# A change to a kernel

A Trainium2 kernel in raw Bass. Each change is traced through the code before it is run; then its result is given, and at the end why.

## The inputs

From the reference program:

~~~python
D_MODEL = 1024
BATCH = 1
SEQ = 512
DEPTH = 1
MIX_WIDTH = D_MODEL
POOL_WIDTH = D_MODEL // 4
POOL_WINDOWS = (2, 4, 8, 16)
POOL_GROUP = POOL_WIDTH // len(POOL_WINDOWS)
HEAD_DIM = 64
ATTN_WIDTH = MIX_WIDTH - POOL_WIDTH
N_HEADS = ATTN_WIDTH // HEAD_DIM
DILATED_CONFIGS = ((128, 1), (512, 4), (2048, 16))
BLOCK = 128
ROPE_THETA = 10000.0
IN_WIDTH = POOL_WIDTH + 3 * ATTN_WIDTH
_FF_RAW = -(-8 * D_MODEL // 3)
D_FF = ((_FF_RAW + 255) // 256) * 256
EPS = 1e-6
DEPTH_2 = 2
CHUNK = 64
N_MIXERS = 2
RET_HEADS = 4
RET_QK_DIM = 256
RET_V_DIM = 512
RET_IN = 2 * RET_HEADS * RET_QK_DIM + 2 * RET_HEADS * RET_V_DIM
SB_HEADS = 16
SB_HEAD_DIM = D_MODEL // SB_HEADS
SB_QBLOCK = 128
FFN_HIDDEN = -(-(8 * D_MODEL) // (3 * 256)) * 256
N_RET = (DEPTH_2 + 1) // 2
N_SB = DEPTH_2 // 2
_drawn_inputs = setup_inputs
def setup_inputs(seed=0):
    out = dict(first_inputs(seed))
    for name, value in second_inputs(seed + 1).items():
        if name != "x":
            out[name + "_2"] = value
    return out
def setup_inputs(seed=0):
    import zlib
    import numpy as np
    out = dict(_drawn_inputs(seed))
    spreads = {}
    factors = {'mix_norm_2': 3.348,
     'ffn_norm_2': 4.622,
     'ret_out_norm_2': 7.667,
     'sb_q_norm_2': 99.496,
     'sb_k_norm_2': 99.315}
    for name, (base, spread) in spreads.items():
        noise = np.random.default_rng([zlib.crc32(name.encode()), seed]).standard_normal(out[name].shape)
        drawn = base * np.exp(spread * noise) if base else spread * noise
        out[name] = __import__('jax').numpy.asarray(drawn.astype(out[name].dtype))
    for name, factor in factors.items():
        out[name] = (out[name] * factor).astype(out[name].dtype)
    return out
~~~

## The kernel

This version passes the check below. Parts that the changes do not touch are left out, as marked.

~~~python
from contextlib import ExitStack
import numpy as np
import concourse.bass as bass
from concourse import mybir
P = 128
T = 512
D = 1024
DC = D // P
FF = 2816
FC = FF // P
HALF = FC // 2
SEVEN = (10, 12, 12)
# ... lines 13 to 60 left out
class Unit:
    def __init__(self, first, i=0, step=0):
        assert step % 2 == 0
        self.s = first % 2
        self.m = i * (step // 2) + first // 2 if step else first // 2
        self.first = first
    def __add__(self, n):
        u = Unit(self.first + n)
        u.m = self.m + ((self.first + n) // 2 - self.first // 2)
        return u
    @property
    def index(self):
        return self.m * 2 + self.s
class Steps:
    def __init__(self, eng, sem):
        self.eng, self.sem, self.base, self.n, self.start = eng, sem, 0, 0, 0
    def at(self, index, per, but=0):
# ... lines 78 to 85 left out
    def wait(self, back=0):
        self.eng.wait_ge(self.sem, self.base + self.n - back)
def build(nc, ins, out_t):
    ctx = ExitStack()
    with ctx:
# ... lines 91 to 94 left out
        def sem(name):
            return ctx.enter_context(nc.semaphore(name))
# ... lines 97 to 119 left out
        TH, _, SH7, SL7, _, HD, _, S3, TL, R = scratch([
            ("TH", [P, 16, T // 2], F32R), ("PHASE_SEVEN", [P, 16]), ("SH7", [P, 28, P], F32R), ("SL7", [P, 28, P], F32R),
            ("PAST_SL7", [P, 112]), ("HD", [P, FC, T]),
            ("G1_SG_U1", [P, 3 * T]), ("S3", [P, 4, P]), ("TL", [P, 16, T // 2], F32R), ("R", [P, DC, P])])
        TB22, _, SUMS7, _, _, _, TSUM = scratch([
            ("TB22", [P, 4, T // 2]), ("UP_TO_SL7", [P, 6 * T + 16 + 28 * P]), ("SUMS7", [P, 28, P]), ("UP_TO_HD", [P, 112]),
            ("HD_TILES", [P, FC * T]), ("G1_TO_S3", [P, 4 * T]), ("TSUM", [P, 16, T // 2])])
# ... lines 127 to 138 left out
        def place(u, chunks=DC):
            if isinstance(u.m, int) and u.index in OWN:
                return OWN[u.index]
            if isinstance(u.m, int) and u.index == 4:
                return RAW7[:], WH[0][:, 0:DC, :], WL[0][:, 0:DC, :]
            return tuple(t[u.s][:, 0:chunks, :] for t in (RAW, WH, WL))
        def back(u):
            return BACK.get(u.index, 2) if isinstance(u.m, int) else 2
# ... lines 147 to 167 left out
        (M3H, M3L, QT3, KT3, VN3, QS, SQH, SQL, RQ, STAY, BETA, ONES, PT3, HEADMEAN, HEADMEAN32, RAW4, WH4, WL4, LEFT) = scratch([
            ("M3H", [P, DC, T], F32R), ("M3L", [P, DC, T], F32R), ("QT3", [P, 2, T]), ("KT3", [P, 2, T]),
            ("VN3", [P, 2, TB, P]), ("QS", [P, 2, T]), ("SQH", [P, T], F32R), ("SQL", [P, T], F32R),
            ("RQ", [P, 2, T]), ("STAY", [P, 2, WIDE]), ("BETA", [P, 2, WIDE]), ("ONES", [P, WIDE]), ("PT3", [P, 2, WIDE]),
# ... lines 172 to 185 left out
        B = [ctx.enter_context(nc.psum_tensor(f"B{n}", [P, T], F32)) for n in range(8)]
# ... lines 187 to 232 left out
        t_input = sem("seven_input_sum")
        t_input_hi = sem("seven_input_sum_hi")
        t_input_lo = sem("seven_input_sum_lo")
# ... lines 236 to 259 left out
        def split_hi(act, u, chunks):
            if not chunks:
                return
            raw, wh, _ = place(u, chunks)
            act.wait_ge(s_raw[u.s], u.m * 16 + 16)
            if isinstance(u.m, int) and u.index in OWN:
                act.wait_ge(s_unit, OWN_FREE[u.index])
            elif not (isinstance(u.m, int) and u.index < 2):
                act.wait_ge(s_hi_used, u.index + 1 - back(u))
            if isinstance(u.m, int) and u.index == 4:
                act.wait_ge(s_lo, 3)
            act.copy(wh, raw).then_inc(s_hi, 1)
        def use_unit(pe, u, bank, chunks, xh, xl, k0=0, start=True, stop=True, before=None):
# ... lines 273 to 278 left out
        def high_part(pe, u, bank, chunks, xh, xl, k0=0, start=True, halfway=None, at=DC // 2):
# ... lines 280 to 287 left out
        def low_part(pe, u, bank, chunks, xh, k0=0, stop=True):
# ... lines 289 to 294 left out
        def start_unit(pe, u, bank, chunks, xh, xl, before, k0=0, start=True):
# ... lines 296 to 306 left out
        def some_chunks(pe, u, bank, which, xh, xl, before, weights=None):
            wh, wl = weights or (WH[u.s], WL[u.s])
            if 0 in which:
                pe.wait_ge(s_hi, u.index + 1)
                pe.wait_ge(s_lo, u.index + 1)
            for c in which:
# ... lines 313 to 316 left out
        def finish_unit(pe, u, bank, chunks, xh, xl, before, k0=0, stop=True, weights=None):
# ... lines 318 to 326 left out
        T1, T2, T3, T4 = (slice(4 * n, 4 * n + 4) for n in range(4))
# ... lines 328 to 391 left out
        b_hm = sem("b_head_means_rounded")
        b_ones = sem("b_row_ends_ready")
        b_mask = sem("b_mask_landed")
        b_qs = sem("b_qk_scaled")
        b_sq = sem("b_qk_squared")
        b_sqh = sem("b_squares_hi")
        b_sql = sem("b_squares_lo")
        b_mean = sem("b_qk_mean")
        b_rq = sem("b_qk_rnorm")
        b_qk = sem("b_qk_ready")
        b_vs = sem("b_v_scaled")
        b_vt = sem("b_v_turned")
        b_v = sem("b_v_ready")
        b_z = sem("b_z_ready")
        b_masked = sem("b_z_masked")
        b_stay = sem("b_stay_ready")
        b_beta = sem("b_beta_ready")
# ... lines 409 to 416 stand in the diff
        ROW_ENDS = (511, 895, 1023, 1279)
        Z_ORDER = ((0, 3, 2, 0), (1, 3, 5, 0), (0, 1, 4, 0), (1, 2, 6, 0), (0, 2, 3, 0), (1, 1, 4, 256), (0, 0, 3, 384),
                   (1, 0, 6, 384))
        def z_pieces(h):
            return ((0, B[(2, 5)[h]][:]), (1024, B[4][:, 256 * h:256 * h + 256]), (512, B[(3, 6)[h]][:]))
        @block.sync
        def _(sp):
            def load_unit(u, source, chunks):
                if isinstance(u.m, int) and (u.index in OWN or u.index in BACK):
                    sp.wait_ge(s_raw[u.s], u.m * 16)
                if not (isinstance(u.m, int) and (u.index < 2 or u.index in OWN)):
                    sp.wait_ge(s_lo, u.index + 1 - back(u))
                sp.dma_start(place(u, chunks)[0], source).then_inc(s_raw[u.s], 16)
            at = {False: 0, True: 0}
            first = 0
            for count, chunks, large in STRETCHES:
                stream = ins["w_large" if large else "w_small"].rearrange("u p (c n) -> u p c n", c=chunks)
# ... lines 434 to 490 left out
        def _(pool):
            def split_lo(u, chunks):
                raw, wh, wl = place(u, chunks)
                pool.wait_ge(s_hi, u.index + 1)
                if not (isinstance(u.m, int) and (u.index < 2 or u.index in OWN)):
# ... lines 496 to 548 left out
        def _(pe):
# ... lines 550 to 558 left out
            def ready_h(which):
                return lambda k: pe.wait_ge(s_h, 8 * which + k + 1)
# ... lines 561 to 610 left out
            def first_units_after_post(u0, which, n, mean):
                units = [(B[bank], *place(Unit(u0 + k))[1:]) for k, bank in enumerate((2, 3, 4))]
# ... lines 613 to 626 left out
                for c in range(DC - 2):
                    chunk(c, SECOND if c < BY_HALVES else slice(0, T), lambda: pe.wait_ge(s_h_hi, 8 * which + c + 1),
                          lambda: pe.wait_ge(s_h, 8 * which + c + 1))
                pe.wait_ge(s_h_hi, 8 * which + DC - 1)
                for bank, wh, _ in units:
                    pe.matmul(bank[:], wh[:, DC - 2, :], HH[:, DC - 2, :], start=False, stop=False)
                pe.wait_ge(s_h, 8 * which + DC - 1)
                for bank, wh, _ in units:
                    pe.matmul(bank[:], wh[:, DC - 2, :], HL[:, DC - 2, :], start=False, stop=False)
                pe.wait_ge(s_h, 8 * which + DC)
# ... lines 637 to 642 left out
            def ffn(f, u0, before, n=None):
                PRO, NS, NC, c0, g0 = OPENING[f], SEVEN[f], CLASSIC[f], CLASSIC_BASE[f], SEVEN_BASE[f]
                def pair(i, before=None):
                    if before is None:
                        pe.wait_ge(s_gate, i + c0)
                    use_unit(pe, Unit(u0, i, 2), B[0][:], DC, HH, HL, before=before)
                    if before is not None and n is not None:
                        mean_of_sum(n)
                    if before is None:
                        pe.wait_ge(s_up, i + c0)
                    use_unit(pe, Unit(u0 + 1, i, 2), B[1][:], DC, HH, HL)
# ... lines 654 to 670 left out
                else:
                    pair(0, before)
# ... lines 673 to 678 left out
                def product(form, xh, xl, rows, cols, bank, done=None, start=False):
                    for c in range(4):
                        wh, wl = SH7[:, form.start + c, :], SL7[:, form.start + c, :]
# ... lines 682 to 691 left out
                def third_and_fourth(c, g):
# ... lines 693 to 698 left out
                    product(Q4, TH, TL, T4, every, c_, t_late)
                def bank_free(c, pair):
                    pe.wait_ge((s_gate, s_up)[c % 2], pair + c0)
                def seven(c, i=None):
# ... lines 703 to 706 left out
                    pair = PRO + c // 2 if i is None else i + (PRO + c // 2)
# ... lines 708 to 717 left out
                    product(Q7, TH, TL, T3, every, c_, t_product, start=True)
                    bank_free(c, pair)
# ... lines 720 to 724 left out
                    product(Q6, TH, TL, T2, every, a, t_product)
# ... lines 726 to 803 left out
            def some_out(b, which):
                if 0 in which:
# ... lines 806 to 809 left out
                some_chunks(pe, Unit(U_OUT1 + b), B[b][:], which, M1H, M1L, ready_m1)
# ... lines 811 to 816 left out
            def attn_stage(j, a):
                u = None if j is None else Unit(U_ATTN + 3 * j)
                first = j == 0
                first_a = a == 0
                ap = None if a is None else a % 2
                def scores():
                    pe.wait_ge(a_qk, a * 2 + 2)
                    if not first_a:
# ... lines 825 to 881 left out
                if a is not None:
                    if not first_a:
# ... lines 884 to 939 left out
            def head_mean(h):
                if isinstance(h, int):
# ... lines 942 to 947 left out
            def ret_head(h, first):
# ... lines 949 to 1075 left out
                for d, bank in enumerate(SUM_BANKS):
# ... lines 1077 to 1094 left out
            def some_out(b, which):
                if 0 in which:
# ... lines 1097 to 1100 left out
                some_chunks(pe, Unit(U_OUT3 + b), B[b][:], which, M3H, M3L, ready_m3)
            def third_hi(which):
                for c in which:
# ... lines 1104 to 1109 left out
            def third_lo(which):
                pe.wait_ge(s_lo, U_LAST + 1)
                for c in which:
# ... lines 1113 to 1115 left out
            def stick_stage(j, jp, a, ap):
                u = None if j is None else Unit(U_SB + 3 * jp, j[1], 6)
                jj = None if j is None else j[0]
                first = isinstance(jj, int) and jj == 0
                first_a = isinstance(a, int) and a == 0
                def z(order):
                    pe.wait_ge(b_qk, jj * 2 + 2)
                    if a is not None:
                        pe.wait_ge(b_pt_dve, a * 4 + 4)
                        pe.wait_ge(b_pt_act, a * 2 + 2)
# ... lines 1126 to 1132 left out
                def turn(h):
# ... lines 1134 to 1136 left out
                    if j is None and h == 1:
                        full, rest = 6, 3
                        pe.wait_ge(b_pt_dve, a * 4 + 2)
                        pe.wait_ge(b_pt_act, a * 2 + 1)
                    elif h == 1:
                        pe.wait_ge(b_pt_dve, a * 4 + 3)
                    else:
                        pe.wait_ge(b_beta, a * 6 + 5)
                    for blocks in (((0, full, 0),), ((1, rest, 0), (3, rest, 384)), ((2, 4, 256 * h),)):
# ... lines 1146 to 1150 left out
                        mm.then_inc(b_turned, 1)
                def values():
                    pe.wait_ge(b_pt_dve, a * 4 + 4)
                    pe.wait_ge(b_pt_act, a * 2 + 2)
# ... lines 1155 to 1158 left out
                    for sb_ in range(TB):
                        w = t_width(sb_)
                        for h in range(2):
                            mm = pe.matmul(B[7][64 * h:64 * h + 64, P * sb_:T], VN3[:, ap, sb_, 64 * h:64 * h + 64],
                                           PT3[:, h, T_AT[sb_]:T_AT[sb_] + w], start=(sb_ == 0),
# ... lines 1164 to 1231 left out
        def _(act):
            EPSC = GAINS[:, G_EPS:G_EPS + 1]
            def square(n, c, b, src):
                if not (n == 0 and isinstance(c, int) and c < 2):
# ... lines 1236 to 1239 left out
            def sum_hi(n):
                act.wait_ge(s_sq_used, 8 * n + 8)
                act.copy(ACCH[:], ACC[:]).then_inc(s_sum_hi, 1)
# ... lines 1243 to 1247 left out
            def input_block(f):
                g_ffn = (G_FFN1, G_FFN2, G_FFN3)[f]
                for c in range(4):
                    act.activation(TB22[:, c, :], X[:, 4 + c, SECOND], ACT.Copy,
                                   scale=gain(g_ffn, 4 + c)).then_inc(t_b22, 1)
            def ffn(f, u0, chunks_after):
                g_ffn = (G_FFN1, G_FFN2, G_FFN3)[f]
                PRO, NS, NC, c0, group0 = OPENING[f], SEVEN[f], CLASSIC[f], CLASSIC_BASE[f], SEVEN_BASE[f]
                def silu(i):
                    act.wait_ge(s_gate, i + (c0 + 1))
                    act.activation(SG[:], G1[:], ACT.Silu).then_inc(s_silu, 1)
                def pair(i, chunks, splits=None, between=None):
                    first, second = (Unit(u0 + 2, i, 2), Unit(u0 + 3, i, 2)) if splits is None else splits
                    if first is not None:
                        split_hi(act, first, chunks)
                    silu(i)
                    if between is not None:
# ... lines 1265 to 1274 stand in the diff
                def load(c, g):
                    act.dma_start(LANDED_1, blocks[g * 2 + 2 * group0]).then_inc(t_landed_1, 16)
                    act.dma_start(LANDED_2[c % 2], blocks[g * 2 + (2 * group0 + 1)]).then_inc(t_landed_2, 16)
                def weight_hi(form, src):
                    act.copy(SH7[:, form, :], src).then_inc(t_hi, 1)
                def summed(g, n):
                    act.wait_ge(t_sum, g * 4 + (4 * group0 + n))
                def singles_hi(g):
                    act.wait_ge(t_landed_1, g * 16 + 16 * (group0 + 1))
                    weight_hi(Q12, LANDED_1)
                def sum_7_hi(g):
                    summed(g, 1)
                    weight_hi(Q7, SUMS7[:, Q7, :])
                def sum_6_hi(g):
                    summed(g, 2)
                    weight_hi(Q6, S6)
# ... lines 1291 to 1304 left out
                def seven(c, i=None, produce=True):
# ... lines 1306 to 1315 left out
                    act.copy(HD[:, g, FIRST], b).then_inc(t_second, 1)
# ... lines 1317 to 1331 left out
                    split_hi(act, Unit(u0 + 2 * PRO + c + 2) if i is None else Unit(u0 + 2 * PRO + c + 2, i, 2), DC)
# ... lines 1333 to 1335 left out
                    act.copy(CW, a).then_inc(t_kept, 1)
# ... lines 1337 to 1339 left out
                        act.wait_ge(t_hidden, g + group0)
                    act.copy(US[:, SECOND], c_).then_inc(t_seventh, 1)
                def hidden_hi(t):
                    if t < NS:
                        act.wait_ge(t_hidden, group0 + t + 1)
                    else:
                        act.wait_ge(s_hidden, c0 + t - NS + 1)
                    act.copy(MH[:, t, :], HD[:, t, :]).then_inc(s_m_hi, 1)
                def some_hidden(tiles):
                    for t in tiles:
                        hidden_hi(t)
                act.preload_act_table(ACT.Silu)
                def first_weights():
                    sum_7_hi(0)
                    sum_6_hi(0)
                if f == 0:
                    pair(0, DC, (None, None))
# ... lines 1357 to 1363 stand in the diff
                    singles_hi(0)
                    split_hi(act, Unit(u0 + 10), DC)
                    first_weights()
                    silu(4)
                    split_hi(act, Unit(u0 + 11), DC)
# ... lines 1369 to 1378 stand in the diff
                    silu(2)
                    split_hi(act, Unit(u0 + 7), DC)
                loops = (NS - 2) // 2
                seven(0)
                with act.Fori(0, loops) as i:
                    seven(1, i)
                    seven(2, i)
                for c in range(2 * loops + 1, NS):
                    seven(c, produce=c < NS - 1)
                end = Unit(u0 + 2 * NC)
                if NS % 2:
                    silu(NC - 2)
                    split_hi(act, Unit(u0 + 2 * NC - 1), DC)
                gate_scaled(NS - 1)
                group_silu(NS - 1)
                act.wait_ge(t_late, 2 * (group0 + NS))
                some_hidden(range(0, 4))
                split_hi(act, end, chunks_after)
# ... lines 1397 to 1399 left out
                split_hi(act, end + 1, chunks_after)
                some_hidden(range(14, FC))
            def outputs(o, n, u0, per, chunks, chunks_after, gain_next=None, begun=False):
                def two(i, after, begun=False, ahead=False):
                    for b in range(2):
# ... lines 1405 to 1412 left out
                        for q in splits:
                            split_hi(act, Unit(u0 + per * b + q + 2, i, 2 * per),
# ... lines 1415 to 1427 left out
            def outputs_post(o, n, u0, per, chunks, gain_post, ahead, behind):
# ... lines 1429 to 1433 left out
                def two(i):
                    for b in range(2):
                        for q in range(per):
                            split_hi(act, Unit(u0 + per * b + q + 2, i, 2 * per), chunks)
# ... lines 1438 to 1443 left out
                for u in ahead:
                    split_hi(act, Unit(u), HALF if u < u0 + DC * per and per == 2 else DC)
                take_square(DC - 2, 0, Unit(u0 + 7 * per - 1))
                for u in behind:
                    split_hi(act, Unit(u), DC)
                take(DC - 2, 0)
            def after_post(t, n, last, updated, banks, means, gain_post, g, split=None):
# ... lines 1451 to 1477 left out
                for c in range(DC):
# ... lines 1479 to 1481 left out
                    if split is not None and c in (4, 6):
                        split_hi(act, split + (c - 4) // 2, DC)
# ... lines 1484 to 1493 left out
            for c in range(DC):
                act.wait_ge(s_x_in[c], 16)
                input_hi(c, G_MIX1)
                if c == 1:
                    act.wait_ge(s_first, 16)
                    act.copy(WH[0][:, 0:4, :], RAW[0][:, 0:4, :]).then_inc(s_first_hi, 1)
                if c == 3:
                    act.wait_ge(s_raw[0], 16)
                    act.copy(WH[0][:, 4:DC, :], RAW[0][:, 4:DC, :]).then_inc(s_hi, 1)
            act.wait_ge(s_second, 16)
            split_hi(act, Unit(1), DC)
            for c in range(DC):
                act.activation(SQ4[:, c, :], X[:, c, :], ACT.Square).then_inc(s_squared, 1)
            split_hi(act, Unit(2), DC)
            split_hi(act, Unit(3), DC)
            act.wait_ge(s_const, 16 * N_CONST)
            act.copy(MEANR[:], MEAN[:]).then_inc(s_mean_r, 1)
            root(0)
            def pool_scale(t):
# ... lines 1513 to 1518 left out
                act.copy(M1H[:, t, :], YT[:]).then_inc(s_m_hi, 1)
            def attn_stage(j, a):
                u = None if j is None else Unit(U_ATTN + 3 * j)
                first_a = a == 0
                ap = None if a is None else a % 2
                def mixed_hi(a):
                    act.wait_ge(a_pv, a + 1)
                    act.copy(M1H[:, a + POOL_TILES, :], B[7][:]).then_inc(s_m_hi, 1)
# ... lines 1527 to 1533 left out
                def swap_halves(n):
                    act.wait_ge(a_cos, j * 2 + n + 1)
                    for q in range(4):
                        o = q ^ 1
                        act.copy(QC[32 * o:32 * o + 32, n, :], B[n][32 * q:32 * q + 32, :]).then_inc(a_swapped, 1)
                def copy_probs(h):
                    hd = a * 2 + h
                    act.wait_ge(a_turned, hd * 3 + 2)
                    if not first_a:
                        act.wait_ge(a_pv, a)
                    act.copy(PT[:, h, 512:1024], B[(3, 6)[h]][:]).then_inc(a_pt_act, 1)
                def copy_v():
                    act.wait_ge(a_vt, a + 1)
                    act.copy(VN1[:, ap, :, :], B[1][:].rearrange("p (t d) -> p t d", t=TB)).then_inc(a_v, 1)
# ... lines 1548 to 1550 left out
                if j is not None:
                    split_hi(act, u + 2, DC)
# ... lines 1553 to 1556 left out
                if a is not None and not first_a:
                    mixed_hi(a - 1)
                if j is not None:
                    split_hi(act, u + 3, DC)
# ... lines 1561 to 1563 left out
                if j is not None:
                    split_hi(act, u + 4, DC)
# ... lines 1566 to 1577 left out
            split_hi(act, Unit(U_FFN1 + 3), DC)
            split_hi(act, Unit(U_FFN1 + 4), DC)
            sum_hi(2)
            input_block(0)
            split_hi(act, Unit(U_FFN1 + 5), DC)
# ... lines 1583 to 1588 left out
            split_hi(act, Unit(U_RET + 4), DC)
            split_hi(act, Unit(U_RET + 5), DC)
            sum_hi(4)
            root(4)
            def ret_tail(h, splits, after_first=None):
                if not isinstance(h, int):
                    act.wait_ge(r_acc, h * 3 + 3)
                    act.copy(ACCH[:], ACC[:]).then_inc(r_sum_hi, 1)
# ... lines 1597 to 1601 left out
                for d in range(RET_VT):
                    if d in (0, 2) and splits is not None:
                        split_hi(act, splits + d // 2, DC)
                    if d == 1 and after_first is not None:
                        split_hi(act, after_first, DC)
                    act.wait_ge(r_p, h * RET_VT + d + 1)
                    act.copy(M2H[:, h * RET_VT + d, :], O2[:, d, :]).then_inc(s_m_hi, 1)
            def ret_head(h):
                first = isinstance(h, int) and h == 0
# ... lines 1611 to 1614 left out
                def qk_hi(n):
                    for c, (hi, x) in enumerate(((QH, QT2), (KH, KT2))[n] for _ in range(RET_QT)):
                        act.wait_ge(r_qk, h * 4 + 2 * n + c + 1)
                        act.copy(hi[:, c, :], x[:, c, :]).then_inc(r_qk_hi, 1)
                def weighted_hi():
                    act.wait_ge(r_w, h * TB + 4)
                    act.copy(SH[:], SC2[:]).then_inc(r_w_hi, 1)
                def take_values(d, bank):
                    act.wait_ge(r_pv, h * RET_VT + d + 1)
                    act.copy(O2[:, d, :], B[bank][:]).then_inc(r_oc, 1)
                    if d >= 2:
                        act.wait_ge(r_acc, h * 3 + d - 1)
                    elif not (isinstance(h, int) and h == 0):
# ... lines 1628 to 1637 left out
                for n in range(6 if first else 4, 7):
                    split_hi(act, unit(n), DC)
                if first:
                    act.wait_ge(r_turned, 1)
                    act.copy(RBT[:], B[7][:].rearrange("p (t d) -> p t d", t=TB)[:, :, 0:1]).then_inc(r_rbt, 1)
# ... lines 1643 to 1646 left out
                for n in range(7, 9):
                    split_hi(act, unit(n), DC)
                qk_hi(0)
                for n in range(9, 11):
                    split_hi(act, unit(n), DC)
                qk_hi(1)
                split_hi(act, unit(11), DC)
                silu(0)
                weighted_hi()
                split_hi(act, unit(12), DC)
                silu(1)
                split_hi(act, unit(13), DC)
                silu(2)
                silu(3)
                for d, bank in enumerate(SUM_BANKS):
                    take_values(d, bank)
            ret_head(0)
            with act.Fori(1, RET_H) as h:
                ret_head(h)
# ... lines 1666 to 1671 stand in the diff
            act.dma_start(HEADMEAN32[:], ins["headmean"]).then_inc(b_tab, 16)
            sum_hi(6)
            root(6)
            act.wait_ge(b_tab, 16)
            act.copy(HEADMEAN[:], HEADMEAN32[:]).then_inc(b_hm, 1)
            act.wait_ge(s_rb, 7)
            act.dma_start(MASK, ins["mask"]).then_inc(b_mask, 16)
            def stick_stage(j, jp, a, ap):
                u = None if j is None else Unit(U_SB + 3 * jp, j[1], 6)
                jj = None if j is None else j[0]
                first = isinstance(jj, int) and jj == 0
                first_a = isinstance(a, int) and a == 0
                def stay(h):
                    for (at, z), masked in zip(z_pieces(h), ((1, 3, 4), (2, 3, 5))[h]):
                        act.wait_ge(b_masked, a * 5 + masked)
                        if not first_a:
                            act.wait_ge(b_left, a * 2 + h - 1)
                        w = z.shape[-1]
                        act.activation(STAY[:, h, at:at + w], z, ACT.Sigmoid, scale=-0.125).then_inc(b_stay, 1)
                def beta(h):
                    if not first_a:
                        act.wait_ge(b_turned, a * 6 + 3 * h - 3)
# ... lines 1694 to 1696 left out
                def copy_turned():
                    hd = a * 2 + 1
                    if not first_a:
                        act.wait_ge(b_pv, a)
                    act.wait_ge(b_turned, hd * 3 + 1)
                    act.copy(PT3[:, 1, 0:512], B[5][:]).then_inc(b_pt_act, 1)
                    act.wait_ge(b_turned, hd * 3 + 3)
                    act.copy(PT3[:, 1, 1024:1280], B[4][:, 256:512]).then_inc(b_pt_act, 1)
                def last_turned(h):
                    act.wait_ge(b_pv, a)
                    act.wait_ge(b_turned, (a * 2 + h) * 3 + 3)
                    act.copy(PT3[:, h, 1024:1280], B[4][:, 256 * h:256 * h + 256]).then_inc(b_pt_act, 1)
                def squares(n):
# ... lines 1710 to 1716 left out
                    act.copy(SQH[:], SQ3[:]).then_inc(b_sqh, 1)
                def mixed_hi(a):
                    act.wait_ge(b_pv, a + 1)
                    act.copy(M3H[:, a, :], B[7][:]).then_inc(s_m_hi, 1)
                def copy_v(a, ap):
                    act.wait_ge(b_vt, a + 1)
                    act.copy(VN3[:, ap, :, :], B[0][:].rearrange("p (t d) -> p t d", t=TB)).then_inc(b_v, 1)
                if a is not None:
                    if not first_a:
                        act.preload_act_table(ACT.Sigmoid)
                    stay(0)
                    if not first_a:
                        copy_v(a, ap)
                    beta(0)
                    stay(1)
                    if not first_a:
                        mixed_hi(a - 1)
                    beta(1)
                if j is not None:
# ... lines 1736 to 1741 stand in the diff
                    rn(0, jj, first)
                    if a is not None:
                        copy_turned()
                    rn(1, jj, first)
                    split_hi(act, u + 4, DC)
                    if a is None:
                        act.preload_act_table(ACT.Sigmoid)
                        copy_v(jj, jp)
                else:
                    last_turned(0)
                    last_turned(1)
                    mixed_hi(a)
            def last_hi():
                act.wait_ge(s_raw[0], Unit(U_LAST).m * 16 + 16)
                act.copy(WH4[:], RAW4[:]).then_inc(s_hi, 1)
            def rn(n, jj, first):
                act.wait_ge(b_mean, jj * 2 + n + 1)
                if not first:
                    act.wait_ge(b_qk, jj * 2 + n - 1)
                act.activation(RQ[:, n, :], B[(7, 1)[n]][:], ACT.Ln, bias=EPSC).then_inc(s_act, 1)
                act.wait_ge(s_act, jj * 2 + n + 1)
                act.activation(RQ[:, n, :], RQ[:, n, :], ACT.Exp, scale=-0.5).then_inc(b_rq, 1)
            stick_stage((0, 0), 0, None, None)
            stick_stage((1, 0), 1, 0, 0)
            with act.Fori(0, PAIRS3 // 2 - 1) as i:
                stick_stage((i * 2 + 2, i + 1), 0, i * 2 + 1, 1)
                stick_stage((i * 2 + 3, i + 1), 1, i * 2 + 2, 0)
            last_hi()
# ... lines 1770 to 1775 stand in the diff
            act.wait_ge(e_taken, 1)
            act.dma_start(out_t[:, DC - 1, FIRST], X[:, DC - 1, FIRST]).then_inc(s_out, 16)
        @block.vector
        def _(dve):
            steps = Steps(dve, s_dve)
            def zero_sum(n):
                dve.memset(ACC[:], 0.0).then_inc(s_zeroed, 1)
            def add_square(n, c, b):
                dve.wait_ge(s_squared, c + (8 * n + 1))
                dve.wait_ge(s_zeroed, SUMS[n])
                if not (n == 0 and isinstance(c, int) and c == 0):
                    dve.wait_ge(s_sq_used, c + 8 * n)
                dve.tensor_tensor(ACC[:], ACC[:], SQ[b][:], ALU.add).then_inc(s_sq_used, 1)
            def input_lo(which, c, g):
                dve.wait_ge(s_h_hi, c + (8 * which + 1))
                dve.scalar_tensor_tensor(out=HL[:, c, :], in0=X[:, c, :], scalar=gain(g, c),
                                         in1=HH[:, c, :].bitcast(F32), op0=ALU.mult,
                                         op1=ALU.subtract).then_inc(s_h, 1)
            def rnorm(n):
                dve.wait_ge(s_rb, n + 1)
            def ffn(f, u0, banks=()):
# ... lines 1797 to 1808 left out
                def pair(i, gate, up):
                    gate_scaled(i, gate)
                    up_and_hidden(i, up)
                d1, t2, t3, t4 = (TSUM[:, form, :] for form in (T1, T2, T3, T4))
                def difference():
                    dve.tensor_tensor(d1, X[:, 0:4, SECOND], X[:, 0:4, FIRST], ALU.subtract).then_inc(t_difference, 1)
                def input_sum_3():
                    for c in range(4):
                        dve.wait_ge(t_b22, 4 * f + c + 1)
                        dve.scalar_tensor_tensor(out=t3[:, c, :], in0=X[:, c, SECOND], scalar=gain(g_ffn, c),
                                                 in1=TB22[:, c, :], op0=ALU.mult,
                                                 op1=ALU.subtract).then_inc(t_input, 1)
                def input_sums_2():
                    dve.wait_ge(t_difference, f + 1)
                    for c in range(4):
                        dve.scalar_tensor_tensor(out=t2[:, c, :], in0=d1[:, c, :], scalar=gain(g_ffn, c),
                                                 in1=TB22[:, c, :], op0=ALU.mult,
                                                 op1=ALU.subtract).then_inc(t_input, 1)
                def input_sums_4():
                    for c in range(4):
                        dve.wait_ge(t_input, 12 * f + 4 + c + 1)
                        dve.scalar_tensor_tensor(out=t4[:, c, :], in0=X[:, 4 + c, FIRST], scalar=gain(g_ffn, 4 + c),
# ... lines 1831 to 1836 stand in the diff
                def input_difference_lo():
                    dve.wait_ge(t_input_hi, 4 * f + 4)
                    for c in range(4):
                        mm = dve.scalar_tensor_tensor(out=TL[:, c, :], in0=TSUM[:, c, :],
                                                      scalar=gain(g_ffn, c), in1=TH[:, c, :].bitcast(F32),
                                                      op0=ALU.mult, op1=ALU.subtract)
                    mm.then_inc(t_input_lo, 1)
                s7, s5 = SUMS7[:, Q7, :], SUMS7[:, Q5, :]
                def summed(g, n):
                    dve.wait_ge(t_sum, g * 4 + (4 * group0 + n))
                def sums_7_6_3(c, g):
                    dve.wait_ge(t_landed_1, g * 16 + 16 * (group0 + 1))
                    dve.wait_ge(t_landed_2, g * 16 + 16 * (group0 + 1))
                    dve.tensor_tensor(s7, A11, A21[c % 2], ALU.add).then_inc(t_sum, 1)
                    summed(g, 1)
                    dve.tensor_tensor(S6, s7, A22[c % 2], ALU.add).then_inc(t_sum, 1)
                    summed(g, 2)
# ... lines 1854 to 1857 left out
                def lo(g, n, form, x):
                    dve.wait_ge(t_hi, g * 6 + (6 * group0 + n))
                    dve.tensor_tensor(SL7[:, form, :], x, SH7[:, form, :].bitcast(F32), ALU.subtract).then_inc(t_lo, 1)
# ... lines 1861 to 1888 left out
                def classical(c, pair):
                    if c % 2:
                        up_and_hidden(pair, B[1][:])
                    else:
                        gate_scaled(pair, B[0][:])
# ... lines 1894 to 1932 left out
                def opening_gate(n):
                    gate_scaled(n, B[banks[n][0]][:])
                def opening_up(n):
                    up_and_hidden(n, B[banks[n][1]][:])
                if f == 0:
# ... lines 1938 to 1942 left out
                    rnorm(2)
                    opening_gate(0)
                    opening_up(0)
                    weights(Unit(u0 + 6))
                    opening_gate(1)
                    opening_up(1)
                    opening_gate(2)
                    weights(Unit(u0 + 7))
                    input_sums_2()
                    opening_up(2)
                    input_sums_4()
                    dve.sem_inc(t_third, 2)
                    dve.sem_inc(t_fourth, 2)
                    weights(Unit(u0 + 8))
                    input_sums_lo(enumerate((T3, T2, T4)))
                    input_difference_lo()
                    opening_gate(3)
                    opening_up(3)
                    weights(Unit(u0 + 9))
                    weights(Unit(u0 + 10))
                    sums_7_6_3(0, 0)
                    opening_gate(4)
                    low_singles(0)
                    opening_up(4)
                    weights(Unit(u0 + 11))
                    lo(0, W7, Q7, s7)
# ... lines 1969 to 1994 stand in the diff
                with dve.Fori(0, loops) as i:
                    seven(1, i)
                    seven(2, i)
                for c in range(2 * loops + 1, NS):
                    seven(c, produce=c < NS - 1)
                last, unit0 = NS - 1, u0 + 2 * PRO
                up_second(last, last)
                classical(last, PRO + last // 2)
                weights(Unit(unit0 + NS))
                weights(Unit(unit0 + NS + 1))
                gate_second(last, last)
                up_first(last, last)
                up_scaled(last)
                group_hidden(last)
                if NS % 2:
                    up_and_hidden(NC - 2, B[1][:])
                    weights(Unit(unit0 + NS + 2))
# ... lines 2012 to 2021 left out
            def outputs(o, n, u0, per, post, which=None, g=None, by_halves=False, third=None, last=False):
                def two(i, banks=(0, 1)):
                    for b in range(2):
# ... lines 2025 to 2030 left out
                        if g is not None:
                            dve.wait_ge(s_taken, c + (8 * o + 1))
                            input_lo(which, c, g)
# ... lines 2034 to 2038 left out
                def rest(c):
                    add_square(n, c, c % 2)
                    input_lo(which, c, g)
                if third is not None:
                    for c, bank in enumerate((0, 1, third[0])):
# ... lines 2044 to 2079 left out
            def after_post(t, base, which, g, n, root, lows={}):
# ... lines 2081 to 2106 left out
                def lo_rest(c):
                    dve.wait_ge(s_x_new, base + c + 1)
                    dve.wait_ge(s_h_hi, 8 * which + c + 1)
# ... lines 2110 to 2131 left out
                rnorm(root)
# ... lines 2133 to 2161 left out
            rnorm(0)
# ... lines 2163 to 2190 left out
            def attn_stage(j, a):
                u = None if j is None else Unit(U_ATTN + 3 * j)
                first = j == 0
                first_a = a == 0
# ... lines 2195 to 2220 left out
                def mask(h):
                    hd = a * 2 + h
                    full, rest = ((2, 3), (5, 6))[h]
                    for n, (tb, bank, at) in enumerate(((3, full, 0), (2, rest, 0), (0, rest, 384), (1, 4, 256 * h))):
# ... lines 2225 to 2241 left out
                def copy_probs(h):
                    hd = a * 2 + h
                    if not first_a:
# ... lines 2245 to 2263 left out
                if a is not None and not first_a:
# ... lines 2265 to 2296 left out
            rnorm(4)
# ... lines 2298 to 2302 left out
            def ret_tail(h):
                if not isinstance(h, int):
# ... lines 2305 to 2318 left out
            def ret_head(h):
                first = isinstance(h, int) and h == 0
# ... lines 2321 to 2374 left out
                for n, (sb_, bank, at) in enumerate(((0, 4, 0), (1, 5, 0), (3, 5, 384), (2, 6, 0))):
# ... lines 2376 to 2379 left out
                weighted_lo()
                dve.wait_ge(r_sg, h * RET_VT + 1)
                scale(10, 3, TA, r_g)
                dve.wait_ge(r_sg, h * RET_VT + 2)
                scale(11, 1, TC, r_g)
                for d in range(1, RET_VT):
                    add_squares(d)
            def lo(h, d):
                t = h * RET_VT + d
                dve.wait_ge(s_m_hi, t + (M_BASE[2] + 1))
                dve.wait_ge(r_p, t + 1)
                dve.tensor_tensor(M2L[:, t, :], O2[:, d, :], M2H[:, t, :].bitcast(F32), ALU.subtract).then_inc(s_m, 1)
            ret_head(0)
            with dve.Fori(1, RET_H) as h:
                ret_head(h)
            steps.at(RET_H, RET_STEPS, RET_VT)
            ret_tail(RET_H - 1)
# ... lines 2397 to 2403 stand in the diff
            rnorm(6)
            def stick_stage(j, jp, a, ap):
                u = None if j is None else Unit(U_SB + 3 * jp, j[1], 6)
                jj = None if j is None else j[0]
                first = isinstance(jj, int) and jj == 0
                def mask_z():
                    both = MASK.rearrange("p (h n) -> p h n", h=2)
                    for n, z, mask in ((1, B[2][:, 384:512], MASK[:, 0:P]), (2, B[5][:, 384:512], MASK[:, 0:P]),
                                       (6, B[4][:].rearrange("p (h n) -> p h n", h=2)[:, :, P:2 * P], both),
                                       (7, B[3][:, 256:512], MASK), (8, B[6][:, 256:512], MASK)):
                        dve.wait_ge(b_z, a * 8 + n)
                        dve.tensor_tensor(z, z, mask, ALU.add).then_inc(b_masked, 1)
                def products(h):
                    dve.wait_ge(b_stay, a * 6 + (3 * h + 3))
                    dve.tensor_tensor_scan(LEFT[:, h, WIDE - 1::-1], STAY[:, h, ::-1], ONES[:, ::-1], 1.0, ALU.mult,
                                           ALU.max).then_inc(b_left, 1)
                def weights(h):
# ... lines 2421 to 2424 left out
                def copy_turned(h, pieces):
                    if not (isinstance(a, int) and a == 0):
                        dve.wait_ge(b_pv, a)
                    for n in pieces:
                        at, bank, o, w = ((0, (2, 5)[h], 0, 512), (512, (3, 6)[h], 0, 512), (1024, 4, 256 * h, 256))[n]
                        if j is None and h == 1:
                            bank = (6, 3)[n]
                        dve.wait_ge(b_turned, a * 6 + (3 * h + n + 1))
                        dve.tensor_copy(PT3[:, h, at:at + w], B[bank][:, o:o + w]).then_inc(b_pt_dve, 1)
# ... lines 2434 to 2446 left out
                def norm_qk(n):
                    dve.wait_ge(b_rq, jj * 2 + n + 1)
                    dve.wait_ge(b_qs, jj * 2 + n + 1)
                    if not (isinstance(jj, int) and jj < 2):
# ... lines 2451 to 2468 left out
                    for end in ROW_ENDS:
                        dve.memset(ONES[:, end:end + 1], 1.0).then_inc(b_ones, 1)
                    norm_qk(1)
                    scale_v()
                    return
                mask_z()
                products(0)
                weights(0)
                products(1)
                if not (isinstance(a, int) and a == 0):
                    mixed_lo(a - 1)
                if j is None:
                    weights(1)
                    copy_turned(0, range(2))
                    copy_turned(1, range(2))
                    mixed_lo(a)
                    return
# ... lines 2486 to 2492 stand in the diff
                norm_qk(0)
                norm_qk(1)
                scale_v()
            stick_stage((0, 0), 0, None, None)
            dve.wait_ge(b_mask, 16)
            dve.wait_ge(b_ones, 3 + len(ROW_ENDS))
            stick_stage((1, 0), 1, 0, 0)
            with dve.Fori(0, PAIRS3 // 2 - 1) as i:
                stick_stage((i * 2 + 2, i + 1), 0, i * 2 + 1, 1)
                stick_stage((i * 2 + 3, i + 1), 1, i * 2 + 2, 0)
# ... lines 2503 to 2509 stand in the diff
    p, t = np.arange(P)[:, None], np.arange(T)[None, :]
    out = {"ident": np.eye(P), "mean": np.full((P, P), 1.0 / D)}
    def angles(half, index):
        freqs = np.power(np.float32(10000.0), (-(np.arange(half) / half)).astype(np.float32)).astype(np.float32)
        return (t.astype(np.float32) * freqs[index]).astype(np.float32).astype(np.float64)
    a1 = angles(32, p % 32)
    out["cos1"], out["sin1"] = np.cos(a1), np.where(p & 32, 1.0, -1.0) * np.sin(a1)
    a2 = angles(P, p)
    out["cos2"], out["sin2"] = np.cos(a2), np.sin(a2)
    dist = T - P + p - t
    branches = ((dist >= 0) & (dist <= P)).astype(int)
    for dilation in (4, 16):
        branches += (dist >= 0) & (dist % dilation == 0)
    out["bias"] = np.where(branches > 0, 8.0 * np.log(np.maximum(branches, 1)), -1e30)
    gamma = 1.0 - 2.0 ** (-5.0 - np.arange(RET_H))
    seen = (t // 64) >= (p // 64)
    out["decay"] = np.stack([np.where(seen, g ** np.abs(t - p) / 16.0, 0.0) for g in gamma])
# ... lines 2527 to 2597 left out
~~~

## The check

Each version is built for the chip and then run in the instruction-level simulator with its race detector on. The run must end, and the outputs must be finite and agree with the reference within bounds. A version can fail by a data race, a semaphore race, a deadlock, NaN or inf, wrong values, a read of memory that it has not written, or a refusal by the build. The simulator fills memory that was never written with NaN and refuses most reads of bytes that still belong to an earlier tile. The race detector takes semaphore waits and drains, with what follows from them, as order. Queue order serves between TensorE's matmuls and transposes, except in the row-tile case below; on another engine it does not order a compute instruction's write after an earlier compute instruction's read, whatever the distance. It also counts as data races, when nothing orders them, two engines on one PSUM bank and 32-partition quadrant, reads included; two matmuls from different row tiles of one tiling mode into one bank and quadrant; and two Pool instructions in which different Q7 cores both read or both write the same 16 partitions, the cores being counted from each operand's start partition. A wait on an engine's compute instruction covers its earlier compute instructions. Most reads of SBUF or PSUM bytes last written under another tensor's name are refused, padding included.

## Change 1, to the kernel above

~~~diff
--- before.py
+++ after.py
@@ -409,8 +409,8 @@
         b_left = sem("b_products_ready")
         b_w = sem("b_weights_ready")
         b_turned = sem("b_weights_turned")
-        b_pt_dve = sem("b_weights_copied_vector")
-        b_pt_act = sem("b_weights_copied_scalar")
+        b_pt_dve = sem("b_weights_copied_first")
+        b_pt_act = sem("b_weights_copied_second")
         b_pv = sem("b_values_summed")
         TAKEN = 4
         SUM_BANKS = (0, 4, 5, 6)
@@ -1265,10 +1265,11 @@
                         between()
                     if second is not None:
                         split_hi(act, second, chunks)
-                def input_sums_hi():
-                    for n, form in enumerate((T3, T2, T4)):
+                def input_sums_hi(which):
+                    for n, form in which:
                         act.wait_ge(t_input, 12 * f + 4 * n + 4)
                         act.copy(TH[:, form, :], TSUM[:, form, :]).then_inc(t_input_hi, 1)
+                def input_difference_hi():
                     for c in range(4):
                         mm = act.activation(TH[:, c, :], TSUM[:, c, :], ACT.Copy, scale=gain(g_ffn, c))
                     mm.then_inc(t_input_hi, 1)
@@ -1357,7 +1358,8 @@
                     pair(1, DC, (Unit(u0 + 6), None))
                     load(0, 0)
                     pair(2, DC, (Unit(u0 + 7), None))
-                    input_sums_hi()
+                    input_sums_hi(enumerate((T3, T2, T4)))
+                    input_difference_hi()
                     split_hi(act, Unit(u0 + 8), DC)
                     split_hi(act, Unit(u0 + 9), DC)
                     silu(3)
@@ -1369,10 +1371,12 @@
                     pair(5, DC)
                 else:
                     pair(0, DC)
-                    input_block(f)
                     load(0, 0)
-                    pair(1, DC)
-                    input_sums_hi()
+                    input_sums_hi(((0, T3), (1, T2)))
+                    split_hi(act, Unit(u0 + 4), DC)
+                    input_sums_hi(((2, T4),))
+                    input_difference_hi()
+                    pair(1, DC, (None, Unit(u0 + 5)))
                     split_hi(act, Unit(u0 + 6), DC)
                     singles_hi(0)
                     first_weights()
@@ -1666,6 +1670,7 @@
             ret_tail(RET_H - 1, None, after_first=Unit(U_RETO + 2))
             outputs(2, 5, U_RETO, 2, DC, DC, gain_next=G_FFN2, begun=True)
             sum_hi(5)
+            input_block(1)
             root(5)
             ffn(1, U_FFN2, HALF)
             outputs(3, 6, U_DOWN2, 2, HALF, DC, gain_next=G_MIX3)
@@ -1736,6 +1741,10 @@
                     split_hi(act, u + 2, DC)
                     if a is not None:
                         act.preload_act_table_set(LOG_EXP)
+                    if first_a:
+                        for n, bank in ((0, 2), (1, 3)):
+                            act.wait_ge(b_turned, n + 1)
+                            act.copy(PT3[:, 0, 512 * n:512 * n + 512], B[bank][:]).then_inc(b_pt_dve, 1)
                     squares(0)
                     split_hi(act, u + 3, DC)
                     squares(1)
@@ -1770,6 +1779,7 @@
             stick_stage(None, None, PAIRS3 - 1, 1)
             outputs(4, 7, U_OUT3, 1, DC, DC, gain_next=G_FFN3, begun=True)
             sum_hi(7)
+            input_block(2)
             root(7)
             ffn(2, U_FFN3, HALF)
             outputs(5, None, U_DOWN3, 2, HALF, 0)
@@ -1831,6 +1841,8 @@
                                                  in1=t2[:, c, :], op0=ALU.mult, op1=ALU.add).then_inc(t_input, 1)
                 def input_sums_lo(which):
                     for n, form in which:
+                        if form == T2:
+                            dve.wait_ge(t_input, 12 * f + 12)
                         dve.wait_ge(t_input_hi, 4 * f + n + 1)
                         dve.tensor_tensor(TL[:, form, :], TSUM[:, form, :], TH[:, form, :].bitcast(F32),
                                           ALU.subtract).then_inc(t_input_lo, 1)
@@ -1969,26 +1981,26 @@
                     lo(0, W6, Q6, S6)
                     opening_gate(5)
                 else:
-                    opening_gate(0)
-                    opening_up(0)
                     difference()
                     input_sum_3()
+                    rnorm({1: 5, 2: 7}[f])
+                    opening_gate(0)
                     input_sums_2()
+                    opening_up(0)
                     input_sums_4()
                     opening_gate(1)
                     dve.wait_ge(s_lo, u0 + 4)
                     weights(Unit(u0 + 4))
+                    input_sums_lo(((0, T3), (1, T2), (2, T4)))
                     opening_up(1)
                     weights(Unit(u0 + 5))
-                    input_sums_lo(((0, T3), (1, T2)))
                     dve.sem_inc(t_third, 2)
                     dve.sem_inc(t_fourth, 2)
                     sums_7_6_3(0, 0)
+                    opening_gate(2)
                     low_singles(0)
                     lo(0, W7, Q7, s7)
-                    opening_gate(2)
                     lo(0, W6, Q6, S6)
-                    input_sums_lo(((2, T4),))
                     input_difference_lo()
                 loops = (NS - 2) // 2
                 seven(0)
@@ -2397,7 +2409,6 @@
             steps.end(RET_H * RET_STEPS)
             outputs(2, 5, U_RETO, 2, False, 3, G_FFN2, by_halves=True)
             sum_lo(5)
-            rnorm(5)
             ffn(1, U_FFN2)
             outputs(3, 6, U_DOWN2, 2, False, 4, G_MIX3)
             sum_lo(6)
@@ -2486,7 +2497,7 @@
                 scale_qk(0)
                 weights(1)
                 squares_lo(0)
-                copy_turned(0, range(3))
+                copy_turned(0, (2,) if isinstance(a, int) and a == 0 else range(3))
                 scale_qk(1)
                 copy_turned(1, range(1, 2))
                 squares_lo(1)
@@ -2503,7 +2514,6 @@
             stick_stage(None, None, PAIRS3 - 1, 1)
             outputs(4, 7, U_OUT3, 1, False, 5, G_FFN3, third=(5, 6))
             sum_lo(7)
-            rnorm(7)
             ffn(2, U_FFN3)
             outputs(5, None, U_DOWN3, 2, False, last=True)
 def tables():
~~~

### Trace

1. The diff in order.
   - `b_pt_dve` and `b_pt_act` get new string names only.
   - `input_sums_hi` takes a list, and `input_difference_hi` is split out (TSUM to TH, `t_input_hi`).
   - The ffn(0) ACT calls follow the new form.
   - ffn(1) and ffn(2) on ACT: `input_block` leaves, and the T3, T2, T4 and difference roundings move ahead of `silu(1)`.
   - `input_block(1)` and `input_block(2)` go between `sum_hi` and `root` (TB22, `t_b22`).
   - In the stick stage with a = 0, ACT copies B[2] and B[3] to PT3 and increments `b_pt_dve`; DVE keeps piece 2.
   - `input_sums_lo` gets a wait before T2.
   - The DVE opening is reordered, and `rnorm(5)` and `rnorm(7)` move into it.

2. Scratch layout in 4-byte words. TH is 16*256 = 4096 words. TB22 is 4*256 = 1024 words at the start, so it shares bytes with TH[:, 0:4]. TSUM's offset is 1024 + (3072+16+3584) + 3584 + 112 + 11264 + 2048 = 24688. TL's is 4096+16+3584+3584+112+11264+1536+512 = 24704. The two differ by 16, so the terms need rechecking.

3. UP_TO_SL7 is `6 * T + 16 + 28 * P` = 3072+16+3584 = 6672. Then 1024+6672 = 7696, and SL7 starts at 4096+16+3584 = 7696. SUMS7 ends at 11280, 112 brings 11392, 11264 brings 22656, and 2048 brings 24704. Step 2's first sum was an arithmetic slip. TSUM lies exactly on TL, form by form.

4. Can `input_difference_hi` overwrite TB22 while DVE still reads it? In f=1, `t_input` rises to 16 (T3), 20 (T2) and 24 (T4). ACT's T4 rounding waits for 12*1+8+4 = 24, and the TB22 readers `input_sum_3` and `input_sums_2` precede that on DVE. The T1 write follows this wait. The same wait covers `difference`, whose d1 ACT reads. For f=2 the number is 36. T3 and T2 roundings write TH chunks 8:12 and 4:8, outside TB22.

5. Can the TL writes destroy TSUM data still needed? TL T2 overwrites t2, which `input_sums_4` reads. The new `dve.wait_ge(t_input, 12 * f + 12)` orders it. T3 and T4 are read by ACT, closed by `t_input_hi` 4f+1 and 4f+3. TL T1 waits for 4f+4, after ACT's last difference activation. In f=0 the added wait is already satisfiable, since `input_sums_4` comes earlier.

6. Is TB22 free when `input_block(1)` runs? ACT has passed `sum_hi(5)`: `s_sq_used` >= 48. All eight squares are added, so every output chunk was taken from PSUM after its last matmul, and PE has finished with the mixed activations. X chunks 4..7 were squared, hence updated. For f=2 the value is 64; M3H occupies [P, 8, 512] words and was read by those matmuls. ffn(0) uses `sum_hi(2)` then `input_block(0)` in the same way. The tenants of the retention layout are left out.

7. Removing `rnorm(5)` before ffn. The printed body is one wait, `s_rb` >= n+1. `difference` and `input_sum_3` use X, gains, TB22 and TSUM, not the norm. X reads follow DVE's waits on `s_squared` from ACT, so the X writes are complete. `rnorm({1: 5, 2: 7}[f])` precedes `opening_gate(0)`, the first printed scaled read. `input_sum_3` waits on `t_b22` 4f+c+1, which ACT raises before `root`, with no dependence back on DVE's later work.

8. Does the new opening cycle?
   - ACT: split u0+2, silu(0), split u0+3, load, T3 (no PE need), T2.
   - DVE reaches t2 after `opening_gate(0)`, which needs PE's first gate unit, whose weights were split before.
   - ACT then splits u0+4, which needs `s_hi_used` >= u0+3, that is unit u0+2, already split.
   - T4 waits for DVE `input_sums_4` behind `opening_up(0)`, fed by silu(0), already issued.
   - DVE: `opening_gate(1)` uses unit u0+2; `weights(Unit(u0+4))` uses the split just made; `input_sums_lo` meets ACT's T3, T2, T4.
   - ACT runs the difference, then silu(1), which needs only gate 1. DVE's `opening_up(1)` follows.
   - ACT splits u0+5, and `weights(Unit(u0+5))` follows. The sums raise `t_sum` before `opening_gate(2)`.
   
   Gate 2 needs unit u0+4, whose low part is done. ACT's `singles_hi` and `first_weights` need landings and `t_sum` 1, 2, both already produced. The PE lines of the opening are left out, but gate 2's printed inputs do not include `low_singles`.

9. `t_input_lo` counts keep the order T3, T2, T4, difference. `t_third` and `t_fourth` still follow the lows of T3 and T2. No count changes.

10. The stick copies. `first_a` is true only in `stick_stage((1, 0), 1, 0, 0)`; it is false with a None, with a loop value, and at PAIRS3-1. The copies use B[2] to PT3[:, 0, 0:512] at `b_turned` 1 and B[3] to 512:1024 at 2, the banks and offsets of DVE pieces 0 and 1. DVE piece 2 waits for 3. fp32 PSUM to SBUF is legal on ACT.

11. Can different increments of `b_pt_dve` meet one wait? In a = 0 there are ACT 2, DVE 1 (h=0), DVE 1 (h=1). `turn(1)` waits for 3. The h=1 copy waits for `b_turned` 5, which PE raises only after that wait. So 3 means precisely ACT's two and DVE's piece 2. `values()` and `z` wait for 4, all increments. In a = 1, DVE's first increment waits for `b_pv` 1, after `values()` of a = 0, and makes 5. The `a * 4 + 2` wait is for j None only. Middle and last stages keep four DVE increments each.

12. Bank and PT3 order. `turn(1)` writes 5, 6, 4 after count 3, so piece 2's read of B[4] is finished. The next `z` follows count 4 and covers ACT's reads of B[2], B[3]. `values()` covers the PT3 writes. `b_turned` itself follows DVE's weights(0), so the early history of the PT3 bytes is inherited.

13. Can ACT's new wait lock? ACT now reaches `squares(0)` only after `turn(0)`. `turn(0)` needs `b_beta` 5, issued earlier by ACT, and the weights of h=0, issued by DVE before `scale_qk(0)`. Unit u+2 is split ahead of the copies. DVE's `squares_lo(0)` waits for ACT's `squares(0)`, which then runs, and piece 2 follows. A cycle would need PE to do head mean 0 before `turn(0)`; those PE lines are left out and no printed line puts it there.

14. The Trainium skill's PSUM page warns that two engines on one bank and quadrant collide, reads included. ACT on 2 and 3 beside DVE on 4 keeps them apart. DVE's masks on those banks precede through the stay and turn chain.

15. No fault follows from the printed lines. The riskiest access is ACT's share of `b_pt_dve`, closed by `pe.wait_ge(b_pt_dve, a * 4 + 3)` together with the h=1 copy's wait on `b_turned` 5. Next is the early T1 rounding over TB22, closed by the wait of ACT's T4 rounding for 12f+12. The remaining doubt is PE's unseen stage order. The forecast is that the version passes.

Verdict before the run: it passes the check (chance of passing: 83 in 100).

### Result

The version passed the check. It also gave the right result on a Trainium2 chip.

## Why change 1 passed

A near version failed with a data race:

~~~text
RaceCondition: Single-core race (core 0)
WRITE(TL) without proper synchronization with prior op READ(TSUM) which is DVE instruction #875, but this WRITE is only synchronized with DVE instructions through #874.
[cut]
~~~

From that version to this one:

~~~diff
--- before.py
+++ after.py
@@ -1842,4 +1842,6 @@
                 def input_sums_lo(which):
                     for n, form in which:
+                        if form == T2:
+                            dve.wait_ge(t_input, 12 * f + 12)
                         dve.wait_ge(t_input_hi, 4 * f + n + 1)
                         dve.tensor_tensor(TL[:, form, :], TSUM[:, form, :], TH[:, form, :].bitcast(F32),
~~~

The easiest break is in `input_sums_lo`. TSUM and TL start at the same word, 24704, so writing `TL[:, T2, :]` overwrites `t2`, which `input_sums_4` reads as `in1=t2[:, c, :]` on the same engine. By the check's rule, Vector queue order does not order that write after the earlier read.

The old gate `t_input_hi` >= 4f+2 proves only ACT's T2 rounding, which waits for `t_input` 12f+8. That is before the four T4 sums, which raise the count to 12f+12. The added `dve.wait_ge(t_input, 12 * f + 12)` waits for all four.

The near version lacks only this wait. Its message has WRITE(TL) against READ(TSUM) in DVE instruction #875, with synchronization through #874. The reader is likely an `input_sums_4` instruction; neither it nor f is named.

The old order ran `opening_up(1)` and `weights(Unit(u0 + 5))` before these lows, and their left-out waits likely protected them. The change moves the lows ahead. The T4 low needs 4f+3, which already follows ACT's wait for 12f+12.

The trace in hindsight. The forecast was right. Step 5 decided it, naming the overwritten t2 and the added `12 * f + 12` wait. Step 2 is false at "TSUM's offset is 24688" and "The two differ by 16": its own terms give 24704 and a difference of 0, as step 3 finds. Step 15 ranked `b_pt_dve` and the T1 rounding first, while the run without the added wait failed at TL. Steps 6, 8, 12 and 13 rested partly on left-out lines: earlier scratch tenants, the PE opening, the PT3 history and the place of head mean 0. The pass settles the doubts of steps 8 and 13 about a cycle and reports no race for 6 and 12 in the simulator; the chip run adds only a right result.

To carry over. When a low-part write aliases a sum buffer and is moved earlier on the Vector engine, check that a wait covers every same-engine reader of that slice; another engine's count may prove only the slice's production.
